# Transformer layer: two feed-forwards around latent (MLA) and differential attention

A Trainium2 kernel in Tile, and a series of changes to it. Each change is traced through the code, then its result is given.

The kernel splits both fp32 operands of each weight product into a rounded high part (`S.copy`) and a remainder (`V.tensor_tensor` subtract), and each such product is three accumulated matmuls into a PSUM bank, mostly of tag "mm"; the attention products are plain matmuls into "tr" banks. `project` turns a weight matrix into units that load by DMA into "raw", split into a pair of the weight ring, and multiply for both token blocks, the second block lagging the first. `later(n, fn)` queues work on a heap keyed by `step[0] + n`, so attention, norms and layout turns are issued between the units. A turn is a 32×32 block transpose on the vector engine followed by four DMAs to a DRAM tile and a DMA back. The build derives the waits for tile accesses from those accesses and gives slots of each tag ("act" 41, "tmp" 6, "mm" 5, "raw" 4) in first-write order.

## The inputs

The reference program's inputs, by name, type and shape:

~~~text
x: float32 [1, 256, 2048]
positions: int32 [1, 256]
ln1_g: float32 [1, 2048]
ln1_b: float32 [1, 2048]
ffn1_w_gate: float32 [1, 2048, 5632]
ffn1_w_up: float32 [1, 2048, 5632]
ffn1_w_down: float32 [1, 5632, 2048]
w_in: float32 [1, 2048, 8256]
mla_q_norm_g: float32 [1, 512]
mla_w_uq: float32 [1, 512, 1536]
mla_kv_norm_g: float32 [1, 512]
mla_w_uk: float32 [1, 512, 1024]
mla_w_uv: float32 [1, 512, 1024]
diff_lambda_q1: float32 [1, 128]
diff_lambda_k1: float32 [1, 128]
diff_lambda_q2: float32 [1, 128]
diff_lambda_k2: float32 [1, 128]
diff_subln_g: float32 [1, 256]
w_branch_mla: float32 [1, 1024, 2048]
w_branch_diff: float32 [1, 1024, 2048]
w_out: float32 [1, 2048, 2048]
ln2_g: float32 [1, 2048]
ln2_b: float32 [1, 2048]
ffn2_w_gate: float32 [1, 2048, 5632]
ffn2_w_up: float32 [1, 2048, 5632]
ffn2_w_down: float32 [1, 5632, 2048]
ln3_g: float32 [1, 2048]
ln3_b: float32 [1, 2048]
~~~

## The kernel

This version passes the check below. Parts that the changes do not touch are left out, as marked.

~~~python
import heapq
import math
from collections import deque
from contextlib import ExitStack, nullcontext
import concourse.bass as bass
import concourse.tile as tile
from concourse import mybir
from concourse.masks import make_identity
from concourse._compat import with_exitstack
F32 = mybir.dt.float32
F32R = mybir.dt.float32r
I32 = mybir.dt.int32
AF = mybir.ActivationFunctionType
ALU = mybir.AluOpType
AX = mybir.AxisListType
P = 128
T = 256
D = 2048
DFF = 5632
KD = D // P
KF = DFF // P
RANK = 512
ROPE = 64
HALF = ROPE // 2
MH = 8
DH = 4
DV = 256
G = 2
SLOTS = 41
LAG = 5
WARM = 12
ALPHA = 2.0 ** 0.25
LN_EPS = 1e-5
RMS_EPS = 1e-6
LAMBDA_INIT = 0.8 - 0.6 * math.exp(-0.0)
MLA_SCALE = 192 ** -0.5
DIFF_SCALE = 128 ** -0.5
SLOPES = [2.0 ** (-2.0 * (h + 1)) for h in range(DH)]
NEG = -3.0e38
MAGIC = 12582912.0
INV_2PI = 0.15915494309189535
HALF_PI = math.pi / 2.0
PI_LO = 3.1415925
# ... lines 44 to 52 left out
def layer_kernel(ctx: ExitStack, tc: tile.TileContext, a: dict, out: bass.AP):
    nc = tc.nc
    V, S, GP, PE = nc.vector, nc.scalar, nc.gpsimd, nc.tensor
    const = ctx.enter_context(tc.tile_pool(name="const", bufs=1))
    wpool = ctx.enter_context(tc.tile_pool(name="wpool", bufs=1))
    apool = ctx.enter_context(tc.tile_pool(name="apool", bufs=1))
    small = ctx.enter_context(tc.tile_pool(name="small", bufs=1))
    psum = ctx.enter_context(tc.tile_pool(name="psum", bufs=1, space=bass.MemoryType.PSUM))
    uid = [0]
    def nm(s):
        uid[0] += 1
        return f"{s}_{uid[0]}"
    def act_tile(shape, dt=F32, name="act"):
        return apool.tile(shape, dt, tag="act", name=nm(name), bufs=SLOTS)
    def tmp_tile(shape, name="tmp", dt=F32):
        return small.tile(shape, dt, tag="tmp", name=nm(name), bufs=6)
    def sm(n, name="sm", dt=F32):
        return small.tile([P, n], dt, tag="sm", name=nm(name), bufs=24)
    def mm_bank(name="mm"):
        return psum.tile([P, 512], F32, tag="mm", name=nm(name), bufs=5)
    def tr_bank(name="tr"):
        return psum.tile([P, 512], F32, tag="tr", name=nm(name), bufs=3)
    ident = const.tile([P, P], F32, name="ident")
    make_identity(nc, ident)
    warm = tr_bank()
    zero = const.tile([P, P], F32, name="zero")
    V.memset(zero, 0.0)
# ... lines 80 to 83 left out
    def later(n, fn):
        uid[0] += 1
        heapq.heappush(todo, (step[0] + n, uid[0], fn))
# ... lines 87 to 90 left out
    def flush():
        while todo:
            heapq.heappop(todo)[2]()
    class Acts:
        def __init__(self, k, name, kept=()):
# ... lines 96 to 101 left out
            self.raws = {}
        def raw(self, q, b):
            if q not in self.raws:
                self.raws[q] = act_tile([P, 2, 512], F32, self.name + "raw")
            return self.raws[q][:, b, :]
        def quad(self, q, b):
# ... lines 108 to 111 left out
            return hi[:, o:o + 4, :], lo[:, o:o + 4, :]
        def put(self, q, b, src, i0=0, n=4):
            hi, lo = self.quad(q, b)
            hi, lo = hi[:, i0:i0 + n, :], lo[:, i0:i0 + n, :]
            if len(src.shape) == 4:
                hi, lo = (v.rearrange("p k (i c) -> p k i c", i=4) for v in (hi, lo))
            self.made[q, b] = split(hi, lo, src)
            self.cast[q, b] = cast[0]
            self.ready.update((4 * q + i0 + i, b) for i in range(n))
        def at(self, which, k, b):
            assert (k, b) in self.ready, (self.name, k, b)
            return self.tiles[k // 8, b][which][:, k % 8, :]
    cast, lows, fetched, turned_out = [None], [None], [None], [None]
    def split(hi, lo, src):
        cast[0] = S.copy(hi, src)
        lows[0] = V.tensor_tensor(out=lo, in0=src, in1=hi.bitcast(F32), op=ALU.subtract)
        return lows[0]
    ring = []
    loaded, prepared, behind = deque(), deque(), deque()
    lag = [0]
    ahead = [0, 0]
    def set_ring(n):
        while len(ring) > n:
            ring.pop(0)
        while len(ring) < n:
            ring.insert(0, [act_tile([P, 1024], F32R, "wring") for _ in range(2)])
    def catch_up(n):
        while len(behind) > n:
            behind.popleft()()
# ... lines 141 to 156 left out
    def look(n_loaded, n_prepared):
        ahead[:] = [n_loaded, n_prepared]
        advance(n_loaded, n_prepared)
# ... lines 160 to 164 left out
    def next_pair():
        assert len(ring) > len(prepared) + lag[0], (len(ring), len(prepared), lag[0])
        catch_up(len(ring) - 1)
        pair = ring.pop(0)
        ring.append(pair)
        return pair
    def triple(o, xh, xl, wh, wl, first, last, again=False):
        PE.matmul(o, xh, wh, start=first, stop=False, skip_group_check=again)
        PE.matmul(o, xh, wl, start=False, stop=False, skip_group_check=again)
        PE.matmul(o, xl, wh, start=False, stop=last, skip_group_check=again)
    def project(w, x, k_tiles, width, done, k0=0, hook=None, between=None, norm=None, free=(3, 7)):
        banks = [None, None]
        units = k_tiles // G
        def products(b, j, pair):
            if j == 0:
                banks[b] = mm_bank()
            o = banks[b][:, :width]
            wh, wl = pair
            for g in range(G):
                k = j * G + g
                xk = k0 + k
                triple(o, x.at(0, xk, b), x.at(1, xk, b), wh[:, g, :], wl[:, g, :], k == 0, k == k_tiles - 1)
            if j == units - 1:
                done(b, banks[b])
        def one(j):
            st = {}
            parts = [slice(i * width, (i + 1) * width) for i in range(G)] if between is not None and j == 0 else [slice(0, G * width)]
            def load():
                st["raw"] = wpool.tile([P, G * width], F32, tag="raw", name=nm("raw"), bufs=4)
                for c in parts:
                    fetched[0] = nc.sync.dma_start(st["raw"][:, c], w[j][:, c])
            def prep():
                pair = [t[:, :G * width] for t in next_pair()]
                waits = ()
                if norm is not None and j >= free[0]:
                    if j >= free[1]:
                        waits = norm.applied[1], norm.root[1]
                    else:
                        waits = norm.x.made[0, 0], norm.root[0] if j == free[0] else norm.x.cast[0, 0]
                with ExitStack() as stack:
                    for i in waits:
                        stack.enter_context(tc.issue_after(i.ins))
                    for c in parts:
                        split(*(t[:, c] for t in pair), st["raw"][:, c])
                st["pair"] = [t.rearrange("p (g n) -> p g n", g=G) for t in pair]
            def second():
                if between is not None:
                    between(j)
                products(1, j, st["pair"])
            return load, prep, lambda: products(0, j, st["pair"]), second
        for j in range(units):
            if hook is not None:
                hook(j)
            unit(*one(j))
    FORMS = (1, 2, 3, 4, 5, 6, 7)
    class Seven:
# ... lines 221 to 231 left out
        def sums(self):
# ... lines 233 to 235 left out
            for out, in0, in1 in ((self.fa[:, 0, :], a1, c1), (self.fb[:, 0, :], a1, a0),
                                  (self.fa[:, 1, :], a0, self.fa[:, 0, :]), (self.fb[:, 1, :], c0, self.fa[:, 1, :])):
                V.tensor_tensor(out=out, in0=in0, in1=in1, op=ALU.subtract)
        def pair(self, src, p0, p1):
            hi, lo = (act_tile([P, 2, 512], F32R, "xs") for _ in range(2))
            if self.order is None:
# ... lines 242 to 261 left out
        def __init__(self, x, q):
            self.at_ = {}
            self.x, self.q = x, q
# ... lines 265 to 284 left out
    line = []
    def behind_split(n):
        return tc.issue_after(line[-n].ins) if len(line) >= n else nullcontext()
    def split_in_line(strict, *a):
        with behind_split(1) if strict else nullcontext():
            line.append(split(*a))
    class Hybrid:
        def __init__(self, x, seven, k_tiles, small=False, extra=None, early=()):
            line.clear()
            self.x, self.seven, self.k_tiles, self.small, self.extra = x, seven, k_tiles, small, extra
# ... lines 295 to 305 left out
        def share(self):
            self.raws["21"] = self.raws["12"]
            self.shared = True
        def group(self, w0, w1, done, wide=False, seeded=False, gates=False):
# ... lines 310 to 312 left out
            R = self.raws
# ... lines 314 to 328 left out
            def begin():
                S.mul(bank("Y")[0], banks["X"], -1.0)
# ... lines 331 to 344 left out
                def load():
                    if s < 2 and load_block in there:
                        return
                    nc.sync.dma_start(R[load_block][s], source(load_block, s))
                def prep():
                    t = R[src][s]
                    last = None
                    if add is not None and (small or p != 7):
                        for i in {0: (0,), 1: tuple(range(1, end_s + 1)), 2: ()}[s]:
                            with nullcontext() if small else behind_split(s + 1):
                                last = V.tensor_tensor(out=R[src][i], in0=R[src][i], in1=R[add[1]][i], op=ALU.add)
                    if not small and p == 6:
                        nc.gpsimd.dma_start(R["12"][s], source("22", s), accum_op=ALU.add)
                    pair = [v[:, :tiles * 512] for v in next_pair()]
                    with tc.issue_after(last.ins) if last is not None and not small else nullcontext():
                        split_in_line(not small, *pair, t)
                    st["pair"] = [v.rearrange("p (g n) -> p g n", g=tiles) for v in pair]
# ... lines 362 to 373 left out
                unit(load if load_block else None, prep, now)
            def plain(n, j, last=False):
                w = (w0, w1)[n]
                names = (("Y", "W"), ("Z", "X"))[n]
                st = {}
                def load():
                    st["raw"] = wpool.tile([P, 1024], F32, tag="raw", name=nm("raw"), bufs=4)
                    fetched[0] = nc.sync.dma_start(st["raw"], w[j])
                def prep():
                    pair = next_pair()
                    split_in_line(not small, *pair, st["raw"])
                    st["pair"] = [v.rearrange("p (g n) -> p g n", g=G) for v in pair]
                def now():
                    wh, wl = st["pair"]
                    for b in range(2):
                        o, first = bank(names[b])
                        for g in range(G):
                            k = 2 * j + g
                            triple(o, self.x.at(0, k, b), self.x.at(1, k, b), wh[:, g, :], wl[:, g, :],
                                   first and g == 0, last and g == 1, n == 1 or seeded)
                    if last:
                        with behind_split(1) if gates else nullcontext():
                            done(1, 0, banks["Z"], n2, ALU.add)
                            done(1, 1, banks["X"], q5, ALU.add)
                unit(load, prep, now)
# ... lines 399 to 414 left out
    class QuadForms:
        def __init__(self, spare):
            self.at_ = {}
            self.spare = spare
        def take(self, *forms):
# ... lines 420 to 427 left out
            return t[:, 0, :len(forms)], t[:, 1, :len(forms)]
        def steps(self, raw):
            def part(which, b):
                return turned(raw()[:, b, :])[:, 2 * which:2 * which + 2]
            def view(t):
                return t.rearrange("p (k i c) -> p k i c", k=2, i=4)
# ... lines 434 to 442 left out
            def first():
                split(*self.take(5, 6), self.fa)
            def second():
                split(*self.take(7, 3), self.fb)
# ... lines 447 to 451 left out
    class Sliced:
# ... lines 453 to 456 left out
        def run(self, w0, w1, units, forms, fold, done, calls, tail=0):
            R = self.R
# ... lines 459 to 465 left out
            for u in units:
                if len(u) == 3:
                    key = plan[u[1]][3]
                    total[key] = total.get(key, 0) + 2
            def sums(key):
                bank = banks[key]
                if key == "A":
# ... lines 473 to 478 left out
                else:
# ... lines 480 to 483 left out
                    else:
                        fold(0, 1, n, -1.0)
                        fold(1, 1, n, 1.0)
            def add(key, xh, xl, wh, wl):
                if key not in banks:
                    banks[key] = tr_bank() if key in ("B", "C", "D") else mm_bank()
# ... lines 490 to 493 left out
                if last:
                    if key in keys:
                        done(*key, banks[key])
                    else:
                        sums(key)
            held = {}
            def product(q, p):
                load_block, src, other, key = plan[p]
                st = {}
                def load():
                    w = (w0, w1)[load_block[1] == "2"]
                    j = 2 * q + (load_block[0] == "2")
                    if load_block == "21":
                        held["21"] = wpool.tile([P, 1024], F32, tag="raw", name=nm("raw"), bufs=4)
                        nc.sync.dma_start(held["21"], w[j])
                    else:
                        assert self.reads[load_block] == 0, (q, p, self.reads)
                        self.reads[load_block] = uses[load_block]
                        nc.sync.dma_start(R[load_block], w[j])
                def prep():
                    t = held["21"] if src == "21" else R[src]
                    if other is not None:
                        V.tensor_tensor(out=t, in0=t, in1=held["21"] if other == "21" else R[other], op=ALU.add)
                    for name in (src, other):
                        if name in R:
                            self.reads[name] -= 1
                    pair = next_pair()
                    split(*pair, t)
                    st["pair"] = [v.rearrange("p (g n) -> p g n", g=G) for v in pair]
                def now():
                    wh, wl = st["pair"]
                    xh, xl = forms[q].at_[p]
                    for g in range(G):
                        add(key, xh[:, g, :], xl[:, g, :], wh[:, g, :], wl[:, g, :])
                unit(load if load_block else None, prep, now)
            def plain(n, j, apart):
                st = {}
                def load():
                    st["raw"] = wpool.tile([P, 1024], F32, tag="raw", name=nm("raw"), bufs=4)
                    fetched[0] = nc.sync.dma_start(st["raw"], (w0, w1)[n][j])
                def prep():
                    pair = next_pair()
                    split(*pair, st["raw"])
                    st["pair"] = [v.rearrange("p (g n) -> p g n", g=G) for v in pair]
                def half(b):
                    wh, wl = st["pair"]
                    for g in range(G):
                        k = 2 * j + g
                        add((n, b), self.at(0, k, b), self.at(1, k, b), wh[:, g, :], wl[:, g, :])
                def both():
                    half(0)
                    half(1)
                if apart:
                    unit(load, prep, lambda: half(0), lambda: half(1))
                else:
                    unit(load, prep, both)
            for i, u in enumerate(units):
# ... lines 551 to 554 left out
                else:
                    plain(*u, i >= len(units) - tail)
    def rows_to_quad(src, b, x, q, gain=None, shift=None, shared=False):
        t = tr_bank()
        for i in range(4):
            PE.transpose(t[:, i * P:(i + 1) * P], src[:, i * P:(i + 1) * P], ident)
        if gain is not None:
            full = x.raw(q, b) if q in x.kept else tmp_tile([P, 512], "full")
            if shared and q % 2 == 1:
                v, o = (u.rearrange("p (i t) -> p i t", i=4) for u in (full, t))
                g, b0 = (u[:, 4 * q:4 * q + 4].unsqueeze(2).to_broadcast([P, 4, P]) for u in (gain, shift))
                with tc.issue_after(x.made[q - 3, b].ins) if q > 2 else nullcontext():
                    V.tensor_tensor(out=v, in0=o, in1=g, op=ALU.mult)
                V.tensor_tensor(out=v, in0=v, in1=b0, op=ALU.add)
            else:
                for i in range(4):
                    k = 4 * q + i
                    S.activation(full[:, i * P:(i + 1) * P], t[:, i * P:(i + 1) * P], AF.Identity,
                                 bias=shift[:, k:k + 1], scale=gain[:, k:k + 1])
            t = full
        x.put(q, b, t.rearrange("p (i t) -> p i t", i=4))
    def rstd(v, eps, n, between=None, root=None):
        ve = sm(n, "ve")
        V.tensor_scalar(out=ve, in0=v, scalar1=eps, scalar2=None, op0=ALU.add)
        sd = sm(n, "sd")
        sqrt = S.activation(sd, ve, AF.Sqrt, scale=4.0)
        if root is not None:
            root.append(sqrt)
        w = sm(n, "w")
        V.tensor_scalar(out=w, in0=v, scalar1=eps, scalar2=-4.0, op0=ALU.add, op1=ALU.mult)
        if between is not None:
            between()
        y = sm(n, "y")
        V.reciprocal(y, sd)
        t = sm(n, "t")
        if n == 1:
            V.scalar_tensor_tensor(out=t, in0=y, scalar=w, in1=y, op0=ALU.mult, op1=ALU.mult)
        else:
            y2 = sm(n, "y2")
            V.tensor_tensor(out=y2, in0=y, in1=y, op=ALU.mult)
            V.tensor_tensor(out=t, in0=y2, in1=w, op=ALU.mult)
        f = sm(n, "f")
        V.scalar_tensor_tensor(out=f, in0=t, scalar=3.0, in1=y, op0=ALU.add, op1=ALU.mult)
        return f
    def turn_out(row, to):
        t = tmp_tile([P, 512], "blocks")
        V.transpose(t, row)
        for i in range(4):
            turned_out[0] = nc.gpsimd.dma_start(to.rearrange("(g r) (i f) -> i r g f", g=4, i=4)[i],
                                t[32 * i:32 * (i + 1), :].rearrange("r (g f) -> r g f", g=4))
    def turned(v):
        return v.rearrange("p (i k c) -> p k i c", i=4, k=4)
    def turn(row, use, wait, more):
        to = dram.tile([P, 512], F32, name=nm("turn"))
        turn_out(row, to)
        def back():
            t = tmp_tile([P, 512], "turned")
            nc.gpsimd.dma_start(t, to)
            later(more, lambda: use(turned(t)))
        later(wait, back)
    def turn_to_quad(row, b, x, q, wait, more):
        turn(row, lambda t: x.put(q, b, t), wait, more)
    def turn_to_cols(row, dst, b, wait, more):
        turn(row, lambda t: S.copy(dst[:, :, b * P:(b + 1) * P].rearrange("p k (i c) -> p k i c", i=4), t), wait, more)
    class LayerNorm:
        def __init__(self, scale, residual, g, bt, each, x=None, cols=None, at=((0, 2, 4, 6), (8, 11, 14, 17)), ahead=None, pending=None, due=(), past=None):
            self.scale = scale
            self.ahead = ahead
            self.x = x
            self.cols = None
            if cols is not None:
                t = tmp_tile([P, 2, KD], "cols")
                nc.gpsimd.dma_start(t.rearrange("p a k -> p (a k)"), cols)
                self.cols = [t[:, i, :] for i in range(2)]
            self.each = each
# ... lines 630 to 633 left out
            self.root = []
            def rows(h, b):
                t = self.z[b][h] = act_tile([P, 1024], F32, "z")
                src = residual[b, :, h * 1024:(h + 1) * 1024]
# ... lines 638 to 643 left out
            def gained(c):
                v = [tmp_tile([P, 512], "gp") for _ in range(2)]
                for t, src in zip(v, pending):
                    with tc.issue_after(fetched[0].ins):
                        nc.sync.dma_start(t, src[0:1, c * 512:(c + 1) * 512].partition_broadcast(P))
                def use(b):
                    z = self.z[b][c // 2][:, (c % 2) * 512:(c % 2) * 512 + 512]
                    with tc.issue_after((past() if past is not None and c == 0 else lows[0]).ins):
                        V.tensor_tensor(out=z, in0=z, in1=v[0], op=ALU.mult)
                    V.tensor_tensor(out=z, in0=z, in1=v[1], op=ALU.add)
                    S.mul(z, z, ALPHA)
# ... lines 655 to 665 left out
            self.stats = [small.tile([P, 4, 6], F32, tag="bn", name=nm("bn"), bufs=4) for _ in range(2)]
        def fold(self, c, b, bank, sign):
            z = self.z[b][c // 2][:, (c % 2) * 512:(c % 2) * 512 + 512]
            V.scalar_tensor_tensor(out=z, in0=bank, scalar=sign * self.scale, in1=z, op0=ALU.mult, op1=ALU.add)
# ... lines 670 to 719 left out
    def ffn(n, x, wgu, wdn, residual, g, bt, each, first=None, between=None, nxt=None, cols=None, norm=None, pending=None):
        hb = {}
        hT = dram.tile([KF // 4, 2, P, 512], F32, name=f"hT{n}")
        def put_h(b, q):
            with behind_split(1):
                turn_out(hb[b, q], hT[q, b])
        def half(c, b, up, gate, wait=0):
            q = c // 2
            sg = tmp_tile([P, 256], "sg")
            S.activation(sg, gate, AF.Silu)
            if c % 2 == 0:
                hb[b, q] = tmp_tile([P, 512], "hb")
            o = (c % 2) * 256
            def product():
                with behind_split(3) if wait else nullcontext():
                    V.tensor_tensor(out=hb[b, q][:, o:o + 256], in0=up, in1=sg, op=ALU.mult)
            if wait:
                later(wait, product)
            else:
                product()
            if c % 2 == 1:
                later(12, lambda: put_h(b, q))
        def gu_done(c, b, bank):
            half(c, b, bank[:, 256:512], bank[:, 0:256])
        def sum_done(c, b, bank, snap, op):
            if snap is None:
                gu_done(c, b, bank)
                return
            t = tmp_tile([P, 512], "gus")
            V.tensor_tensor(out=t, in0=bank, in1=snap, op=op)
            half(c, b, t[:, 256:512], t[:, 0:256], 1)
        got, hq = {}, {}
        def get_h(q):
            raw = got[q] = act_tile([P, 2, 512], F32, "hraw")
            with tc.issue_after(turned_out[0].ins):
                for b in range(2):
                    nc.gpsimd.dma_start(raw[:, b, :], hT[q, b])
        def split_h(q):
            raw = got.pop(q)
            hq[q] = [act_tile([P, 2, 4, P], F32R, "h") for _ in range(2)]
            for b in range(2):
                split(*(t[:, b].rearrange("p k (i c) -> p k i c", i=4) for t in hq[q]), turned(raw[:, b, :]))
        def h_at(which, k, b):
            return hq[k // 4][which][:, b, k % 4, :]
# ... lines 764 to 787 left out
        for p in range(1, KF // 4):
            if p == KF // 4 - 1:
                for i, q in enumerate((3, 4, 0)):
                    later(3 + 3 * i, lambda q=q: get_h(q))
                later(13, lambda: split_h(3))
                later(16, lambda: split_h(4))
            hy.group(wgu[2 * p], wgu[2 * p + 1],
                     lambda n, b, bank, snap, op, p=p: sum_done(2 * p + n, b, bank, snap, op),
                     p > 1, p > 1)
        ln = LayerNorm(0.5, residual, g, bt, each, nxt, cols,
                       ((24, 26, 48, 50) if pending is None else (13, 14, 60, 62), (94, 97, 100, 103)),
                       35 if cols is None else None, pending, () if pending is None else (17, 32, 67, 82))
        if n == 1:
            later(70, setup)
        spare = []
# ... lines 803 to 805 left out
        def quad_units(quads):
            return [(m, 2 * q + i) for q in quads for m in range(2) for i in range(2)]
# ... lines 808 to 821 left out
            def call(i, fn):
                calls.setdefault(max(i, 0), []).append(fn)
# ... lines 824 to 844 left out
        def hook(j):
            if j == u:
                fn()
        return hook
    def widen():
        set_ring(LAG + 5)
        lag[0] = LAG
    mask = const.tile([P, 384], F32, name="mask")
    bias = [const.tile([P, 384], F32, name=f"bias{h}") for h in range(DH)]
    sincos = const.tile([P, 2, 2, HALF], F32, name="sincos")
    lam = const.tile([P, 1], F32, name="lam")
    subg = const.tile([P, DV], F32, name="subg")
    def setup():
# ... lines 858 to 909 left out
        V.tensor_scalar(out=subg, in0=sg, scalar1=1.0 - LAMBDA_INIT, scalar2=None, op0=ALU.mult)
    def rope(dst1, dst2, src, b, heads):
        v = src.rearrange("p (h j i) -> p h j i", h=heads, j=2)
        n = heads * ROPE
        tc_ = tmp_tile([P, heads, 2, HALF], "ropec")
        ts_ = tmp_tile([P, heads, 2, HALF], "ropes")
        sin = sincos[:, b, 0, :].unsqueeze(1).unsqueeze(1).to_broadcast([P, heads, 2, HALF])
        cos = sincos[:, b, 1, :].unsqueeze(1).unsqueeze(1).to_broadcast([P, heads, 2, HALF])
        V.tensor_tensor(out=tc_, in0=v, in1=cos, op=ALU.mult)
        V.tensor_tensor(out=ts_, in0=v, in1=sin, op=ALU.mult)
        V.tensor_tensor(out=dst1, in0=tc_[:, :, 0, :], in1=ts_[:, :, 1, :], op=ALU.subtract)
        V.tensor_tensor(out=dst2, in0=ts_[:, :, 0, :], in1=tc_[:, :, 1, :], op=ALU.add)
    def to_cols(row, dst, b, n):
        t = tr_bank()
        for i in range(n):
            PE.transpose(t[:, i * P:(i + 1) * P], row[:, i * P:(i + 1) * P], ident)
        S.copy(dst[:, 0:n, b * P:(b + 1) * P], t[:, :n * P].rearrange("p (i t) -> p i t", i=n))
    def softmax(s, scale, bias_t):
# ... lines 928 to 934 left out
        p = small.tile([P, 384], F32, tag="p", name=nm("p"), bufs=3)
# ... lines 936 to 941 left out
    SEG = ((0, P), (P, 384))
    def p_cols(p):
        t = tr_bank()
        for i in range(3):
            PE.transpose(t[:, i * P:(i + 1) * P], p[:, i * P:(i + 1) * P], ident)
        pt = small.tile([P, 384], F32, tag="p", name=nm("pt"), bufs=3)
        S.copy(pt, t[:, 0:384])
        return pt
    def mixer(x):
        c_row = [act_tile([P, 1024], F32, "c_row") for _ in range(2)]
        kr_row = [tmp_tile([P, T], "kr_row") for _ in range(2)]
        gain = act_tile([P, 1024], F32, "gain")
        nc.gpsimd.dma_start(gain, a["c_gain"].partition_broadcast(P))
        cn = Acts(8, "cn")
        turns = {}
        seven = Seven(x.raws, None, x)
        for i, f in enumerate(seven.steps):
            later(14 + 2 * i, f)
        krT = act_tile([P, 2, T], F32, "krT")
        def c_norm(b, i):
# ... lines 962 to 970 left out
            turns[i, b] = dram.tile([P, 512], F32, name=nm("turn"))
            later(2, lambda: turn_out(c, turns[i, b]))
        def cq_done(b, bank):
            S.copy(c_row[b][:, 0:RANK], bank)
            c_norm(b, 0)
        def ckv1_done(b, bank):
            S.copy(c_row[b][:, 512:768], bank[:, 0:256])
        def ckv2_done(b, bank):
            S.copy(c_row[b][:, 768:1024], bank[:, 0:256])
            later(28 + 7 * b, lambda: c_norm(b, 1))
            kr = kr_row[b]
# ... lines 982 to 984 left out
                          kr[:, 0:96].rearrange("p (a c) -> p a c", a=3)[:, 0:3:2])
            later(7, lambda: to_cols(kr, krT, b, 2))
        project(a["wc0"], x, KD, 512, cq_done)
        narrow_to(6)
        project(a["wc1"], x, KD, 256, ckv1_done)
        project(a["wc2"], x, KD, 320, ckv2_done)
        def cols_proj(w, xx, kt, name, k0=0, more=10):
            dst = act_tile([P, 4, T], F32, name)
            def done(b, bank):
                t = tmp_tile([P, 512], name + "r")
                S.copy(t, bank)
                later(1, lambda: turn_to_cols(t, dst, b, 4, more))
            project(w, xx, kt, 512, done, k0)
            return dst
        gate_rows = dram.tile([4, 2, 2, P, 512], F32, name="gates")
        def whole(t, bank, snap, op):
            if snap is None:
                S.copy(t, bank)
            else:
                V.tensor_tensor(out=t, in0=bank, in1=snap, op=op)
        def keep_gate(i, f, b, bank, snap=None, op=None):
            t = tmp_tile([P, 512], "gate")
            whole(t, bank, snap, op)
            nc.gpsimd.dma_start(gate_rows[f, i, b], t)
        look(3, 4)
        hy = Hybrid(x, seven, KD, True)
        for i, f in ((0, 0), (1, 0), (0, 2)):
            w = (a["wgm"], a["wgd"])[i]
            hy.group(w[f], w[f + 1], lambda n, b, bank, snap, op, i=i, f=f: keep_gate(i, f + n, b, bank, snap, op),
                     False, f == 2, True)
        def pair_cols(w, name):
            dst = [act_tile([P, 4, T], F32, name) for _ in range(2)]
            def done(n, b, bank, snap, op):
                t = tmp_tile([P, 512], name + "r")
                whole(t, bank, snap, op)
                later(1, lambda: turn_to_cols(t, dst[n], b, 4, 10))
            hy.group(w[0], w[1], done, False, True)
            return dst
        hy.share()
        dqT = pair_cols(a["wdq"], "dqT")
        dkT = pair_cols(a["wdk"], "dkT")
        dv = [act_tile([P, 1024], F32, "dv") for _ in range(2)]
        hy.group(a["wdv"][0], a["wdv"][1], lambda n, b, bank, snap, op: whole(
            dv[b][:, n * 512:(n + 1) * 512], bank, snap, op), False, True)
        look(0, 0)
        back = {}
        def c_back(j):
            if j == 0:
                for key, src in turns.items():
                    back[key] = tmp_tile([P, 512], "turned")
                    nc.gpsimd.dma_start(back[key], src)
            if j >= 4:
                i, b = divmod(j - 4, 2)
                cn.put(i, b, turned(back[i, b]))
        def gate(i, f, hook=None):
            project((a["wgm"], a["wgd"])[i][f], x, KD, 512, lambda b, bank: keep_gate(i, f, b, bank), hook=hook)
        od = Acts(MH, "od")
        def diff_head(h):
            st = {}
            def scores():
                pr = []
                for m in range(2):
                    s = tr_bank()
                    i = 2 * h + m
                    for b, (lo, hi) in enumerate(SEG):
                        PE.matmul(s[:, lo:hi], dqT[i // 4][:, i % 4, b * P:(b + 1) * P],
                                  dkT[i // 4][:, i % 4, 0:hi - lo], start=True, stop=True)
                    pr.append(softmax(s, DIFF_SCALE, bias[h]))
                (p1, r1), (p2, r2) = pr
                rl = sm(2, "rl")
                V.tensor_scalar(out=rl, in0=r2, scalar1=lam, scalar2=None, op0=ALU.mult)
                for b, (lo, hi) in enumerate(SEG):
                    V.tensor_scalar(out=p2[:, lo:hi], in0=p2[:, lo:hi], scalar1=rl[:, b:b + 1], scalar2=None,
                                    op0=ALU.mult)
                    V.scalar_tensor_tensor(out=p1[:, lo:hi], in0=p1[:, lo:hi], scalar=r1[:, b:b + 1],
                                           in1=p2[:, lo:hi], op0=ALU.mult, op1=ALU.subtract)
                st["p"] = p1
            def turn():
                st["pt"] = p_cols(st["p"])
            def values():
                pt = st["pt"]
                o = tr_bank()
                dvh = [t[:, h * DV:(h + 1) * DV] for t in dv]
                PE.matmul(o[:, 0:DV], pt[:, 0:P], dvh[0], start=True, stop=True)
                PE.matmul(o[:, DV:2 * DV], pt[:, P:T], dvh[0], start=True, stop=False)
                PE.matmul(o[:, DV:2 * DV], pt[:, T:384], dvh[1], start=False, stop=True)
                ss = sm(2, "oss")
                junk = tmp_tile([P, 512], "junk")
                for b in range(2):
                    S.activation(junk[:, b * DV:(b + 1) * DV], o[:, b * DV:(b + 1) * DV], AF.Square,
                                 accum_out=ss[:, b:b + 1])
                ms = sm(2, "oms")
                V.tensor_scalar(out=ms, in0=ss, scalar1=1.0 / DV, scalar2=None, op0=ALU.mult)
                r = rstd(ms, RMS_EPS, 2)
                orow = tmp_tile([P, 512], "orow")
                for b in range(2):
                    V.scalar_tensor_tensor(out=orow[:, b * DV:(b + 1) * DV], in0=o[:, b * DV:(b + 1) * DV],
                                           scalar=r[:, b:b + 1], in1=subg, op0=ALU.mult, op1=ALU.mult)
                st["o"] = orow
            def turn2():
                t = tr_bank()
                for i in range(4):
                    PE.transpose(t[:, i * P:(i + 1) * P], st["o"][:, i * P:(i + 1) * P], ident)
                tv = t.rearrange("p (b i t) -> p b i t", b=2, i=2)
                for b in range(2):
                    od.put(h // 2, b, tv[:, b], (h % 2) * 2, 2)
            return scores, turn, values, turn2
        for h in range(DH):
            for i, f in enumerate(diff_head(h)):
                later(2 + 5 * h + 3 * i + i // 3, f)
        gate(1, 2, c_back)
        qT = [cols_proj(a["wuq"][c], cn, 4, "qT") for c in range(2)]
        qrT = act_tile([P, 4, T], F32, "qrT")
        def qr_done(b, bank):
            t = tmp_tile([P, 512], "qr")
            tv = t.rearrange("p (j h i) -> p j h i", j=2, h=MH)
            rope(tv[:, 0], tv[:, 1], bank, b, MH)
            later(1, lambda: turn_to_cols(t, qrT, b, 4, 10))
        project(a["wuq"][2], cn, 4, 512, qr_done)
        kT = [cols_proj(a["wuk"][c], cn, 4, "kT", 4, 8) for c in range(2)]
        v = [act_tile([P, 1024], F32, "v") for _ in range(2)]
        for c in range(2):
            project(a["wuv"][c], cn, 4, 512, lambda b, bank, c=c: S.copy(v[b][:, c * 512:(c + 1) * 512], bank), 4)
        om = Acts(MH, "om")
        def mla_head(h):
            st = {}
            def scores():
                s = tr_bank()
                for b, (lo, hi) in enumerate(SEG):
                    n = hi - lo
                    PE.matmul(s[:, lo:hi], qT[h // 4][:, h % 4, b * P:(b + 1) * P], kT[h // 4][:, h % 4, 0:n],
                              start=True, stop=False)
                    PE.matmul(s[:, lo:hi], qrT[:, h % 4, b * P:(b + 1) * P], krT[:, h // 4, 0:n],
                              start=False, stop=True)
                p, r = softmax(s, MLA_SCALE, mask)
                for b, (lo, hi) in enumerate(SEG):
                    V.tensor_scalar(out=p[:, lo:hi], in0=p[:, lo:hi], scalar1=r[:, b:b + 1], scalar2=None,
                                    op0=ALU.mult)
                st["p"] = p
            def turn():
                st["pt"] = p_cols(st["p"])
            def values():
                pt = st["pt"]
                o = tr_bank()
                PE.matmul(o[:, 0:T], v[0][:, h * P:(h + 1) * P], pt[:, 0:T], start=True, stop=False)
                PE.matmul(o[:, P:T], v[1][:, h * P:(h + 1) * P], pt[:, T:384], start=False, stop=True)
                for b in range(2):
                    om.put(h // 4, b, o[:, b * P:(b + 1) * P].unsqueeze(1), h % 4, 1)
# ... lines 1133 to 1147 left out
        def branch_diff(f):
            t = diff_rows[f] = act_tile([P, 2, 512], F32, "diff")
            project(a["wbd"][f], od, MH, 512, lambda b, bank: S.copy(t[:, b, :], bank))
        def branch_mla(f):
            g0, g1 = gates.pop(f)
            y = diff_rows.pop(f)
            for t in (g0, g1):
                S.activation(t, t, AF.Sigmoid)
            def done(b, bank):
                V.tensor_tensor(out=y[:, b, :], in0=y[:, b, :], in1=g1[:, b, :], op=ALU.mult)
                V.tensor_tensor(out=g0[:, b, :], in0=bank, in1=g0[:, b, :], op=ALU.mult)
                V.tensor_tensor(out=y[:, b, :], in0=y[:, b, :], in1=g0[:, b, :], op=ALU.add)
                if f < 2:
                    later(1, lambda: turn_to_quad(y[:, b, :], b, yq, f, 4, 6))
                else:
                    later(2, lambda: rows_to_quad(y[:, b, :], b, yq, f))
            project(a["wbm"][f], om, MH, 512, done)
        for f in range(4):
            branch_diff(f)
        for f in range(4):
            branch_mla(f)
        return yq
    def narrow_to(n):
        lag[0] = 1
        catch_up(1)
        set_ring(n)
    dram = ctx.enter_context(tc.tile_pool(name="dram", bufs=1, space=bass.MemoryType.DRAM))
    res = [dram.tile([2, P, D], F32, name=f"res{i}") for i in range(2)]
# ... lines 1176 to 1180 left out
    def first_tokens(j):
        if j % 2 == 0:
            load_x(j // 2, 0)
    def second_tokens(j):
        if j % 2 == 0:
            load_x(j // 2, 1)
    set_ring(LAG + 5)
    def keep(i):
        def each(b, c, z):
            nc.gpsimd.dma_start(res[i][b, :, c * 512:(c + 1) * 512], z)
        return each
# ... lines 1192 to 1204 left out
    catch_up(0)
def _turned_rows(w):
    k, n = w.shape
    return w.reshape(k // 512, 4, 4, 32, n).transpose(0, 2, 1, 3, 4).reshape(k, n)
def _turned_cols(w):
    k, n = w.shape
    return w.reshape(k, n // 512, 4, 4, 32).transpose(0, 1, 3, 2, 4).reshape(k, n)
def _chunks(w, width):
    k, n = w.shape
    return w.reshape(k // (G * P), G, P, n // width, width).transpose(3, 0, 2, 1, 4).reshape(
        n // width, k // (G * P), P, G * width)
def _layout(i):
# ... lines 1217 to 1231 left out
    r["wc2"] = _chunks(win[:, 768:1088], 320)[0]
    r["wdq"] = _chunks(_turned_cols(win[:, 1088:2112]), 512)
    r["wdk"] = _chunks(_turned_cols(win[:, 2112:3136]), 512)
    r["wdv"] = _chunks(win[:, 3136:4160], 512)
    r["wgm"] = _chunks(win[:, 4160:6208], 512)
    r["wgd"] = _chunks(win[:, 6208:8256], 512)
    uq = w["mla_w_uq"].reshape(RANK, MH, 192)
    uq = np.concatenate([_turned_cols(uq[:, :, 0:128].reshape(RANK, 1024)), uq[:, :, 128:].reshape(RANK, 512)], axis=1)
    r["wuq"] = _chunks(_turned_rows(uq), 512)
    r["wuk"] = _chunks(_turned_rows(_turned_cols(w["mla_w_uk"])), 512)
    r["wuv"] = _chunks(_turned_rows(w["mla_w_uv"]), 512)
    r["wbm"] = _chunks(w["w_branch_mla"], 512)
    r["wbd"] = _chunks(w["w_branch_diff"], 512)
    r["w_out"] = _chunks(np.concatenate([_turned_rows(w["w_out"][:1024]), w["w_out"][1024:]]), 512)
    pos = i["positions"]
    r["pos_row"] = pos.reshape(1, T)
    r["pos_col"] = pos.reshape(2, P).T
    r["inv_freq"] = np.power(np.float32(10000.0), -np.arange(HALF, dtype=np.float32) / np.float32(HALF)).reshape(1, HALF)
    r["c_gain"] = np.concatenate([i["mla_q_norm_g"], i["mla_kv_norm_g"]], axis=1)
    r["subln_g"] = i["diff_subln_g"]
    r["lam"] = np.concatenate([i["diff_lambda_q1"], i["diff_lambda_q2"], i["diff_lambda_k1"], i["diff_lambda_k2"]], axis=1)
    for k in ("ln1", "ln2", "ln3"):
        r[k + "_g"], r[k + "_b"] = i[k + "_g"], i[k + "_b"]
        r[k + "_cols"] = np.concatenate([i[k + n].reshape(KD, P).T for n in ("_g", "_b")], axis=1)
    return {k: np.ascontiguousarray(v) for k, v in r.items()}
def _build(arrays):
    import numpy as np
    import concourse.bacc as bacc
    nc = bacc.Bacc("TRN2", target_bir_lowering=False, num_devices=1)
    aps = {k: nc.dram_tensor(f"in_{k}_dram", v.shape, mybir.dt.from_np(v.dtype), kind="ExternalInput").ap()
           for k, v in arrays.items()}
    out = nc.dram_tensor("out_0_dram", (T, D), F32, kind="ExternalOutput").ap()
# ... lines 1264 to 1273 left out
~~~

## The check

Each version is built for the chip and then run in the instruction-level simulator with its race detector on. The run must end, and the outputs must be finite and agree with the reference within bounds. A version can fail by a data race (a PSUM bank conflict among them), a semaphore race, a deadlock, NaN or inf, wrong values, a read of memory that it has not written, or a refusal by the build. The simulator fills memory that was never written with NaN and refuses most reads of bytes that still belong to an earlier tile. Tile gives a tile its slot at its first write; tiles of one tag take their slots in the order in which the code first writes them, while other ready work may be reordered; a deadlock over slots is found when the kernel is built.

## Change 1, to the kernel above

~~~diff
--- before.py
+++ after.py
@@ -604,16 +604,16 @@
                                 t[32 * i:32 * (i + 1), :].rearrange("r (g f) -> r g f", g=4))
     def turned(v):
         return v.rearrange("p (i k c) -> p k i c", i=4, k=4)
-    def turn(row, use, wait, more):
+    def turn(row, use, wait, more, roomy=False):
         to = dram.tile([P, 512], F32, name=nm("turn"))
         turn_out(row, to)
         def back():
-            t = tmp_tile([P, 512], "turned")
+            t = act_tile([P, 512], F32, "turned") if roomy else tmp_tile([P, 512], "turned")
             nc.gpsimd.dma_start(t, to)
             later(more, lambda: use(turned(t)))
         later(wait, back)
     def turn_to_quad(row, b, x, q, wait, more):
-        turn(row, lambda t: x.put(q, b, t), wait, more)
+        turn(row, lambda t: x.put(q, b, t), wait, more, True)
     def turn_to_cols(row, dst, b, wait, more):
         turn(row, lambda t: S.copy(dst[:, :, b * P:(b + 1) * P].rearrange("p k (i c) -> p k i c", i=4), t), wait, more)
     class LayerNorm:
@@ -793,7 +793,7 @@
                 later(16, lambda: split_h(4))
             hy.group(wgu[2 * p], wgu[2 * p + 1],
                      lambda n, b, bank, snap, op, p=p: sum_done(2 * p + n, b, bank, snap, op),
-                     p > 1, p > 1)
+                     1 < p < KF // 4 - 1, p > 1)
         ln = LayerNorm(0.5, residual, g, bt, each, nxt, cols,
                        ((24, 26, 48, 50) if pending is None else (13, 14, 60, 62), (94, 97, 100, 103)),
                        35 if cols is None else None, pending, () if pending is None else (17, 32, 67, 82))
@@ -947,6 +947,18 @@
         pt = small.tile([P, 384], F32, tag="p", name=nm("pt"), bufs=3)
         S.copy(pt, t[:, 0:384])
         return pt
+    def turn_p(p, keep, more):
+        t = tmp_tile([P, 384], "pblocks")
+        V.transpose(t, p)
+        to = dram.tile([P, 384], F32, name=nm("pturn"))
+        nc.gpsimd.dma_start(to, t)
+        def back():
+            pt = small.tile([P, 384], F32, tag="p", name=nm("pt"), bufs=3)
+            for k in range(4):
+                nc.gpsimd.dma_start(pt[32 * k:32 * (k + 1), :].rearrange("f (b i c) -> f b i c", b=3, i=4),
+                                    to.rearrange("(i f) (b k c) -> k f b i c", i=4, b=3, k=4)[k])
+            keep["pt"] = pt
+        later(more, back)
     def mixer(x):
         c_row = [act_tile([P, 1024], F32, "c_row") for _ in range(2)]
         kr_row = [tmp_tile([P, T], "kr_row") for _ in range(2)]
@@ -1030,15 +1042,17 @@
         back = {}
         def c_back(j):
             if j == 0:
-                for key, src in turns.items():
-                    back[key] = tmp_tile([P, 512], "turned")
-                    nc.gpsimd.dma_start(back[key], src)
+                pairs = [act_tile([P, 2, 512], F32, "turned") for _ in range(2)]
+                for (i, b), src in turns.items():
+                    back[i, b] = pairs[i][:, b, :]
+                    nc.gpsimd.dma_start(back[i, b], src)
             if j >= 4:
                 i, b = divmod(j - 4, 2)
                 cn.put(i, b, turned(back[i, b]))
         def gate(i, f, hook=None):
             project((a["wgm"], a["wgd"])[i][f], x, KD, 512, lambda b, bank: keep_gate(i, f, b, bank), hook=hook)
         od = Acts(MH, "od")
+        orows = {}
         def diff_head(h):
             st = {}
             def scores():
@@ -1060,7 +1074,7 @@
                                            in1=p2[:, lo:hi], op0=ALU.mult, op1=ALU.subtract)
                 st["p"] = p1
             def turn():
-                st["pt"] = p_cols(st["p"])
+                turn_p(st["p"], st, 2)
             def values():
                 pt = st["pt"]
                 o = tr_bank()
@@ -1076,22 +1090,20 @@
                 ms = sm(2, "oms")
                 V.tensor_scalar(out=ms, in0=ss, scalar1=1.0 / DV, scalar2=None, op0=ALU.mult)
                 r = rstd(ms, RMS_EPS, 2)
-                orow = tmp_tile([P, 512], "orow")
+                if h % 2 == 0:
+                    orows[h // 2] = act_tile([P, 2, 512], F32, "orow")
+                orow = orows[h // 2][:, :, (h % 2) * DV:(h % 2) * DV + DV]
                 for b in range(2):
-                    V.scalar_tensor_tensor(out=orow[:, b * DV:(b + 1) * DV], in0=o[:, b * DV:(b + 1) * DV],
+                    V.scalar_tensor_tensor(out=orow[:, b, :], in0=o[:, b * DV:(b + 1) * DV],
                                            scalar=r[:, b:b + 1], in1=subg, op0=ALU.mult, op1=ALU.mult)
-                st["o"] = orow
-            def turn2():
-                t = tr_bank()
-                for i in range(4):
-                    PE.transpose(t[:, i * P:(i + 1) * P], st["o"][:, i * P:(i + 1) * P], ident)
-                tv = t.rearrange("p (b i t) -> p b i t", b=2, i=2)
-                for b in range(2):
-                    od.put(h // 2, b, tv[:, b], (h % 2) * 2, 2)
-            return scores, turn, values, turn2
+                if h % 2 == 1:
+                    rows = orows.pop(h // 2)
+                    for b in range(2):
+                        later(2 + b, lambda b=b: turn_to_quad(rows[:, b, :], b, od, h // 2, 2, 3))
+            return scores, turn, values
         for h in range(DH):
             for i, f in enumerate(diff_head(h)):
-                later(2 + 5 * h + 3 * i + i // 3, f)
+                later(1 + 5 * h + (0, 3, 8)[i], f)
         gate(1, 2, c_back)
         qT = [cols_proj(a["wuq"][c], cn, 4, "qT") for c in range(2)]
         qrT = act_tile([P, 4, T], F32, "qrT")
@@ -1157,10 +1169,7 @@
                 V.tensor_tensor(out=y[:, b, :], in0=y[:, b, :], in1=g1[:, b, :], op=ALU.mult)
                 V.tensor_tensor(out=g0[:, b, :], in0=bank, in1=g0[:, b, :], op=ALU.mult)
                 V.tensor_tensor(out=y[:, b, :], in0=y[:, b, :], in1=g0[:, b, :], op=ALU.add)
-                if f < 2:
-                    later(1, lambda: turn_to_quad(y[:, b, :], b, yq, f, 4, 6))
-                else:
-                    later(2, lambda: rows_to_quad(y[:, b, :], b, yq, f))
+                later(1, lambda: turn_to_quad(y[:, b, :], b, yq, f, *((4, 6) if f < 2 else (3, 3) if f == 2 else (1, 2))))
             project(a["wbm"][f], om, MH, 512, done)
         for f in range(4):
             branch_diff(f)
@@ -1241,8 +1250,8 @@
     r["wuk"] = _chunks(_turned_rows(_turned_cols(w["mla_w_uk"])), 512)
     r["wuv"] = _chunks(_turned_rows(w["mla_w_uv"]), 512)
     r["wbm"] = _chunks(w["w_branch_mla"], 512)
-    r["wbd"] = _chunks(w["w_branch_diff"], 512)
-    r["w_out"] = _chunks(np.concatenate([_turned_rows(w["w_out"][:1024]), w["w_out"][1024:]]), 512)
+    r["wbd"] = _chunks(_turned_rows(w["w_branch_diff"]), 512)
+    r["w_out"] = _chunks(_turned_rows(w["w_out"]), 512)
     pos = i["positions"]
     r["pos_row"] = pos.reshape(1, T)
     r["pos_col"] = pos.reshape(2, P).T
~~~

The change sends the differential heads' probabilities, `od` rows and the `yq` rows of `f` 2 and 3 through DRAM turns instead of PE transposes, reorders `w_branch_diff` and `w_out` rows, moves several `tmp` tiles to `act`, and makes the last feed-forward group non-wide. Two things are to be checked: whether the 41 `act` slots serve every tile in first-write order, and whether `turn_p` delivers the complete transposed `pt` before `values` reads it.

`act` slots go out in first-write order. Count one step per unit, with the first unit of `gate(1, 2, c_back)` as step 0. `values` of head 2 runs at 1 + 10 + 8 = 19 and first writes `orow`, now an `act` tile. The first copy into `qT` comes at 9 + 1 + 4 + 10 = 24, so it must follow that write.

The `qT` banks and the first `qr` bank finish at steps 9 to 13, so five `tmp` tiles "turned" are written at 14 to 18 for copies at 24 to 28. The second `kT` fills a sixth, `name + "r"`, at 17. At 18 its `turn_out` needs "blocks", and six of six slots are held. The sixth is read only by that transpose. The other five wait for copies behind `orow`. `orow` needs `r`, hence the `S.activation` writing "junk", a `tmp` tile of step 19 queued behind "blocks". No slot can come free.

`turn_p` holds: four DMAs, one per `k`, fill all 128 partitions of `pt`, and `values` comes three steps after `back`. The build stops at the circle.

Verdict: it deadlocks.

Result: the version deadlocked.

~~~text
DeadlockException: Deadlock detected!
Tile mm_1164_8540 (needed by I-8541, InstMatmult from kernel.py::172) is waiting for a slot of tag 'mm' of pool 'psum' (bufs=5); all of that tag's slots are held by mm_1082_8382, mm_1093_8406, mm_1119_8474, mm_1123_8487, mm_1130_8523.
Tile blocks_1088_8394 (needed by I-8395, InstStreamTranspose from kernel.py::601) is waiting for a slot of tag 'tmp' of pool 'small' (bufs=6); all of that tag's slots are held by kTr_1080_8380, turned_1021_8213, turned_1033_8247, turned_1057_8313, turned_1071_8354, turned_1083_8389.
Tile raw_1221_8814 (needed by I-8815, InstDMACopy from kernel.py::195) is waiting for a slot of tag 'raw' of pool 'wpool' (bufs=4); all of that tag's slots are held by raw_1194_8685, raw_1197_8705, raw_1207_8746, raw_1210_8769.
[cut]
~~~

## Change 2, to the kernel above

This one passes the check and is taken as given; a later change starts from it.

~~~diff
--- before.py
+++ after.py
@@ -731,8 +731,7 @@
                 hb[b, q] = tmp_tile([P, 512], "hb")
             o = (c % 2) * 256
             def product():
-                with behind_split(3) if wait else nullcontext():
-                    V.tensor_tensor(out=hb[b, q][:, o:o + 256], in0=up, in1=sg, op=ALU.mult)
+                V.tensor_tensor(out=hb[b, q][:, o:o + 256], in0=up, in1=sg, op=ALU.mult)
             if wait:
                 later(wait, product)
             else:
@@ -751,9 +750,8 @@
         got, hq = {}, {}
         def get_h(q):
             raw = got[q] = act_tile([P, 2, 512], F32, "hraw")
-            with tc.issue_after(turned_out[0].ins):
-                for b in range(2):
-                    nc.gpsimd.dma_start(raw[:, b, :], hT[q, b])
+            for b in range(2):
+                nc.gpsimd.dma_start(raw[:, b, :], hT[q, b])
         def split_h(q):
             raw = got.pop(q)
             hq[q] = [act_tile([P, 2, 4, P], F32R, "h") for _ in range(2)]
@@ -793,7 +791,7 @@
                 later(16, lambda: split_h(4))
             hy.group(wgu[2 * p], wgu[2 * p + 1],
                      lambda n, b, bank, snap, op, p=p: sum_done(2 * p + n, b, bank, snap, op),
-                     p > 1, p > 1)
+                     1 < p < KF // 4 - 1, p > 1)
         ln = LayerNorm(0.5, residual, g, bt, each, nxt, cols,
                        ((24, 26, 48, 50) if pending is None else (13, 14, 60, 62), (94, 97, 100, 103)),
                        35 if cols is None else None, pending, () if pending is None else (17, 32, 67, 82))
@@ -1091,7 +1089,7 @@
             return scores, turn, values, turn2
         for h in range(DH):
             for i, f in enumerate(diff_head(h)):
-                later(2 + 5 * h + 3 * i + i // 3, f)
+                later(2 + 6 * h + 3 * i + i // 3, f)
         gate(1, 2, c_back)
         qT = [cols_proj(a["wuq"][c], cn, 4, "qT") for c in range(2)]
         qrT = act_tile([P, 4, T], F32, "qrT")
~~~

## Change 3, to the kernel above

~~~diff
--- before.py
+++ after.py
@@ -604,16 +604,16 @@
                                 t[32 * i:32 * (i + 1), :].rearrange("r (g f) -> r g f", g=4))
     def turned(v):
         return v.rearrange("p (i k c) -> p k i c", i=4, k=4)
-    def turn(row, use, wait, more):
+    def turn(row, use, wait, more, roomy=False):
         to = dram.tile([P, 512], F32, name=nm("turn"))
         turn_out(row, to)
         def back():
-            t = tmp_tile([P, 512], "turned")
+            t = act_tile([P, 512], F32, "turned") if roomy else tmp_tile([P, 512], "turned")
             nc.gpsimd.dma_start(t, to)
             later(more, lambda: use(turned(t)))
         later(wait, back)
     def turn_to_quad(row, b, x, q, wait, more):
-        turn(row, lambda t: x.put(q, b, t), wait, more)
+        turn(row, lambda t: x.put(q, b, t), wait, more, True)
     def turn_to_cols(row, dst, b, wait, more):
         turn(row, lambda t: S.copy(dst[:, :, b * P:(b + 1) * P].rearrange("p k (i c) -> p k i c", i=4), t), wait, more)
     class LayerNorm:
@@ -793,7 +793,7 @@
                 later(16, lambda: split_h(4))
             hy.group(wgu[2 * p], wgu[2 * p + 1],
                      lambda n, b, bank, snap, op, p=p: sum_done(2 * p + n, b, bank, snap, op),
-                     p > 1, p > 1)
+                     1 < p < KF // 4 - 1, p > 1)
         ln = LayerNorm(0.5, residual, g, bt, each, nxt, cols,
                        ((24, 26, 48, 50) if pending is None else (13, 14, 60, 62), (94, 97, 100, 103)),
                        35 if cols is None else None, pending, () if pending is None else (17, 32, 67, 82))
@@ -947,6 +947,18 @@
         pt = small.tile([P, 384], F32, tag="p", name=nm("pt"), bufs=3)
         S.copy(pt, t[:, 0:384])
         return pt
+    def turn_p(p, keep, more):
+        t = tmp_tile([P, 384], "pblocks")
+        V.transpose(t, p)
+        to = dram.tile([P, 384], F32, name=nm("pturn"))
+        nc.gpsimd.dma_start(to, t)
+        def back():
+            pt = small.tile([P, 384], F32, tag="p", name=nm("pt"), bufs=3)
+            for k in range(4):
+                nc.gpsimd.dma_start(pt[32 * k:32 * (k + 1), :].rearrange("f (b i c) -> f b i c", b=3, i=4),
+                                    to.rearrange("(i f) (b k c) -> k f b i c", i=4, b=3, k=4)[k])
+            keep["pt"] = pt
+        later(more, back)
     def mixer(x):
         c_row = [act_tile([P, 1024], F32, "c_row") for _ in range(2)]
         kr_row = [tmp_tile([P, T], "kr_row") for _ in range(2)]
@@ -1039,6 +1051,7 @@
         def gate(i, f, hook=None):
             project((a["wgm"], a["wgd"])[i][f], x, KD, 512, lambda b, bank: keep_gate(i, f, b, bank), hook=hook)
         od = Acts(MH, "od")
+        orows = {}
         def diff_head(h):
             st = {}
             def scores():
@@ -1060,7 +1073,7 @@
                                            in1=p2[:, lo:hi], op0=ALU.mult, op1=ALU.subtract)
                 st["p"] = p1
             def turn():
-                st["pt"] = p_cols(st["p"])
+                turn_p(st["p"], st, 2)
             def values():
                 pt = st["pt"]
                 o = tr_bank()
@@ -1076,22 +1089,20 @@
                 ms = sm(2, "oms")
                 V.tensor_scalar(out=ms, in0=ss, scalar1=1.0 / DV, scalar2=None, op0=ALU.mult)
                 r = rstd(ms, RMS_EPS, 2)
-                orow = tmp_tile([P, 512], "orow")
+                if h % 2 == 0:
+                    orows[h // 2] = act_tile([P, 2, 512], F32, "orow")
+                orow = orows[h // 2][:, :, (h % 2) * DV:(h % 2) * DV + DV]
                 for b in range(2):
-                    V.scalar_tensor_tensor(out=orow[:, b * DV:(b + 1) * DV], in0=o[:, b * DV:(b + 1) * DV],
+                    V.scalar_tensor_tensor(out=orow[:, b, :], in0=o[:, b * DV:(b + 1) * DV],
                                            scalar=r[:, b:b + 1], in1=subg, op0=ALU.mult, op1=ALU.mult)
-                st["o"] = orow
-            def turn2():
-                t = tr_bank()
-                for i in range(4):
-                    PE.transpose(t[:, i * P:(i + 1) * P], st["o"][:, i * P:(i + 1) * P], ident)
-                tv = t.rearrange("p (b i t) -> p b i t", b=2, i=2)
-                for b in range(2):
-                    od.put(h // 2, b, tv[:, b], (h % 2) * 2, 2)
-            return scores, turn, values, turn2
+                if h % 2 == 1:
+                    rows = orows.pop(h // 2)
+                    for b in range(2):
+                        later(2 + b, lambda b=b: turn_to_quad(rows[:, b, :], b, od, h // 2, 2, 3))
+            return scores, turn, values
         for h in range(DH):
             for i, f in enumerate(diff_head(h)):
-                later(2 + 5 * h + 3 * i + i // 3, f)
+                later(1 + 5 * h + (0, 3, 8)[i], f)
         gate(1, 2, c_back)
         qT = [cols_proj(a["wuq"][c], cn, 4, "qT") for c in range(2)]
         qrT = act_tile([P, 4, T], F32, "qrT")
@@ -1099,9 +1110,9 @@
             t = tmp_tile([P, 512], "qr")
             tv = t.rearrange("p (j h i) -> p j h i", j=2, h=MH)
             rope(tv[:, 0], tv[:, 1], bank, b, MH)
-            later(1, lambda: turn_to_cols(t, qrT, b, 4, 10))
+            later(1, lambda: turn_to_cols(t, qrT, b, 4, 5))
         project(a["wuq"][2], cn, 4, 512, qr_done)
-        kT = [cols_proj(a["wuk"][c], cn, 4, "kT", 4, 8) for c in range(2)]
+        kT = [cols_proj(a["wuk"][c], cn, 4, "kT", 4, 5) for c in range(2)]
         v = [act_tile([P, 1024], F32, "v") for _ in range(2)]
         for c in range(2):
             project(a["wuv"][c], cn, 4, 512, lambda b, bank, c=c: S.copy(v[b][:, c * 512:(c + 1) * 512], bank), 4)
@@ -1157,10 +1168,7 @@
                 V.tensor_tensor(out=y[:, b, :], in0=y[:, b, :], in1=g1[:, b, :], op=ALU.mult)
                 V.tensor_tensor(out=g0[:, b, :], in0=bank, in1=g0[:, b, :], op=ALU.mult)
                 V.tensor_tensor(out=y[:, b, :], in0=y[:, b, :], in1=g0[:, b, :], op=ALU.add)
-                if f < 2:
-                    later(1, lambda: turn_to_quad(y[:, b, :], b, yq, f, 4, 6))
-                else:
-                    later(2, lambda: rows_to_quad(y[:, b, :], b, yq, f))
+                later(1, lambda: turn_to_quad(y[:, b, :], b, yq, f, *((4, 6) if f < 2 else (3, 3) if f == 2 else (1, 2))))
             project(a["wbm"][f], om, MH, 512, done)
         for f in range(4):
             branch_diff(f)
@@ -1241,8 +1249,8 @@
     r["wuk"] = _chunks(_turned_rows(_turned_cols(w["mla_w_uk"])), 512)
     r["wuv"] = _chunks(_turned_rows(w["mla_w_uv"]), 512)
     r["wbm"] = _chunks(w["w_branch_mla"], 512)
-    r["wbd"] = _chunks(w["w_branch_diff"], 512)
-    r["w_out"] = _chunks(np.concatenate([_turned_rows(w["w_out"][:1024]), w["w_out"][1024:]]), 512)
+    r["wbd"] = _chunks(_turned_rows(w["w_branch_diff"]), 512)
+    r["w_out"] = _chunks(_turned_rows(w["w_out"]), 512)
     pos = i["positions"]
     r["pos_row"] = pos.reshape(1, T)
     r["pos_col"] = pos.reshape(2, P).T
~~~

The change sends differential probabilities, `od` rows and all `yq` rows through DRAM turns, reorders the matching weights, makes the last feed-forward group non-wide and shortens the `qrT` and `kT` delays. Two things are to be checked: whether the six `tmp` slots serve `c_back`'s four "turned" tiles alongside "pblocks" and the other tiles in first-write order, and whether `od` and `yq` match the `_turned_rows` weight order.

`c_back` writes its four "turned" tiles at unit 0 of `gate(1, 2, c_back)`, taken as step 0 with one step per unit, and `cn.put` reads them at units 4 to 7. "pblocks" comes at 4, 9, 14 and 19. The four tiles of `c_back` are read before the next "turned" tiles of `tmp` are written.

`qT` banks finish at 9 to 12 and the first `qr` bank at 13, so five more "turned" tiles are written at 14 to 18. The second `kT` writes `name + "r"` at 17 and needs "blocks" at 18, with all six slots held. That tile waits for the "blocks" transpose. The five wait for copies into `qrT` (18 + 5 = 23) and `qT` (from 24), `act` tiles behind `orow`, which head 2 first writes at 1 + 10 + 8 = 19. `orow` needs `r`, from the `S.activation` into "junk", a `tmp` tile of step 19 behind "blocks". The circle is closed.

A turn puts feature 128g + 32k + r at k-tile k, partition 32g + r, exactly `_turned_rows`, now applied to all of `wbd` and `w_out`. The values match, but the build deadlocks first.

Verdict: it deadlocks.

Result: the version deadlocked.

~~~text
DeadlockException: Deadlock detected!
Tile mm_1166_8542 (needed by I-8543, InstMatmult from kernel.py::172) is waiting for a slot of tag 'mm' of pool 'psum' (bufs=5); all of that tag's slots are held by mm_1084_8384, mm_1095_8408, mm_1121_8476, mm_1125_8489, mm_1132_8525.
Tile blocks_1090_8396 (needed by I-8397, InstStreamTranspose from kernel.py::601) is waiting for a slot of tag 'tmp' of pool 'small' (bufs=6); all of that tag's slots are held by kTr_1082_8382, turned_1023_8215, turned_1035_8249, turned_1059_8315, turned_1073_8356, turned_1085_8391.
Tile raw_1223_8816 (needed by I-8817, InstDMACopy from kernel.py::195) is waiting for a slot of tag 'raw' of pool 'wpool' (bufs=4); all of that tag's slots are held by raw_1196_8691, raw_1199_8709, raw_1209_8749, raw_1212_8771.
[cut]
~~~

## Change 4, on top of change 2

~~~diff
--- before.py
+++ after.py
@@ -121,7 +121,7 @@
         def at(self, which, k, b):
             assert (k, b) in self.ready, (self.name, k, b)
             return self.tiles[k // 8, b][which][:, k % 8, :]
-    cast, lows, fetched, turned_out = [None], [None], [None], [None]
+    cast, lows, fetched = [None], [None], [None]
     def split(hi, lo, src):
         cast[0] = S.copy(hi, src)
         lows[0] = V.tensor_tensor(out=lo, in0=src, in1=hi.bitcast(F32), op=ALU.subtract)
@@ -600,7 +600,7 @@
         t = tmp_tile([P, 512], "blocks")
         V.transpose(t, row)
         for i in range(4):
-            turned_out[0] = nc.gpsimd.dma_start(to.rearrange("(g r) (i f) -> i r g f", g=4, i=4)[i],
+            nc.gpsimd.dma_start(to.rearrange("(g r) (i f) -> i r g f", g=4, i=4)[i],
                                 t[32 * i:32 * (i + 1), :].rearrange("r (g f) -> r g f", g=4))
     def turned(v):
         return v.rearrange("p (i k c) -> p k i c", i=4, k=4)
@@ -1015,7 +1015,7 @@
             def done(n, b, bank, snap, op):
                 t = tmp_tile([P, 512], name + "r")
                 whole(t, bank, snap, op)
-                later(1, lambda: turn_to_cols(t, dst[n], b, 4, 10))
+                later(1, lambda: turn_to_cols(t, dst[n], b, 4, 5))
             hy.group(w[0], w[1], done, False, True)
             return dst
         hy.share()
@@ -1028,9 +1028,10 @@
         back = {}
         def c_back(j):
             if j == 0:
-                for key, src in turns.items():
-                    back[key] = tmp_tile([P, 512], "turned")
-                    nc.gpsimd.dma_start(back[key], src)
+                pairs = [act_tile([P, 2, 512], F32, "turned") for _ in range(2)]
+                for (i, b), src in turns.items():
+                    back[i, b] = pairs[i][:, b, :]
+                    nc.gpsimd.dma_start(back[i, b], src)
             if j >= 4:
                 i, b = divmod(j - 4, 2)
                 cn.put(i, b, turned(back[i, b]))
~~~

The change removes the `turned_out` record, shortens the `turn_to_cols` delay in `pair_cols` from ten steps to five, and has `c_back` load its four blocks into two `act` tiles instead of four `tmp` tiles. Two things are to be checked: whether `act` slots come free for `pairs` in first-write order, and whether the copies into `dqT` and `dkT` still follow the DMAs that fill their "turned" tiles.

`pairs` needs two `act` slots at unit 0 of `gate(1, 2, c_back)`. Around it stand six ring pairs after `narrow_to(6)`, 12 tiles; `x`, 16 k-tiles at eight per tile, two token blocks, high and low, 8; `krT`, 1; `dqT`, `dkT` and `dv`, 6; `c_row` and `gain`, at most 3. With `pairs` that is at most 32, and the four tiles of `cn` make 36 of 41. The hybrid products read their operands in `hy.group` calls issued earlier, so none of them waits on `pairs`. `cn.put` reads the four halves at units 4 to 7, before `od` is first written at step 12. Slots suffice, and `tmp` loses four tiles.

In `turn`, `back` starts the DMA into `t` and only then queues the copy with `later(more, ...)`. The copy reads that tile, so it waits for the DMA's completion semaphore whatever `more` is. Five steps only place it earlier, holding the `tmp` slot for less time; the four steps before `back` are unchanged. `turned_out` already has no reader in `get_h`. Both places hold.

Verdict: it passes the check.

Result: the version passed the check.
